# Temporary for the first-half gate projection and the timing of its transposing step, inside the opening token product of the mLSTM / pooling / memory-attention block

A Trainium2 kernel in Tile, reviewed for correctness before it was run.

## The reference

~~~python
import jax, jax.numpy as jnp
from jax import lax
import numpy as np
D_MODEL = 1024
BATCH = 1
SEQ = 2048
DEPTH = 1
CHUNK = 64
GROUP_W = 512
N_GROUPS = 3
D_MIX = N_GROUPS * GROUP_W
H_A = 4
DH_A = GROUP_W // H_A
CONV_K = 4
POOL_WINDOWS = (2, 4, 8, 16)
N_POOL = len(POOL_WINDOWS)
DC_B = GROUP_W // N_POOL
H_C = 4
DH_C = GROUP_W // H_C
N_MEM = 256
EPS = 1e-6
_SIZES = (2 * GROUP_W, GROUP_W, GROUP_W, GROUP_W, 2 * H_A, GROUP_W, GROUP_W, GROUP_W, GROUP_W)
N_IN = sum(_SIZES)
_OFFS = tuple(int(v) for v in np.cumsum(_SIZES)[:-1])
kernel_name = "hybrid_mlstm_pool_memattn_block"
def rmsnorm(x, g):
    xf = x.astype(jnp.float32)
    y = xf * lax.rsqrt(jnp.mean(xf * xf, axis=-1, keepdims=True) + EPS)
    return (y * g.astype(jnp.float32)).astype(x.dtype)
def causal_dwconv(x, w, b):
    S = x.shape[1]
    xp = jnp.pad(x, ((0, 0), (CONV_K - 1, 0), (0, 0)))
    return b + sum(xp[:, j:j + S] * w[j] for j in range(CONV_K))
def mlstm_chunkwise(q, k, v, ig, logf):
    B, S, H, D = q.shape
    NC, L = S // CHUNK, CHUNK
    to_c = lambda a: a.reshape(B, NC, L, H, D).transpose(0, 3, 1, 2, 4)
    q, k, v = to_c(q), to_c(k), to_c(v)
    ig = ig.reshape(B, NC, L, H).transpose(0, 3, 1, 2)
    logf = logf.reshape(B, NC, L, H).transpose(0, 3, 1, 2)
    b = jnp.cumsum(logf, axis=-1)
    bL = b[..., -1]
    g = bL[..., None] - b + ig
    gmax = jnp.max(g, axis=-1)
    w = jnp.exp(g - gmax[..., None])
    kv_loc = jnp.einsum('bhcld,bhcle->bhcde', k * w[..., None], v)
    n_loc = jnp.einsum('bhcld,bhcl->bhcd', k, w)
    def step(carry, inp):
        C, n, m = carry
        kv_c, n_c, bL_c, gmax_c = inp
        m_new = jnp.maximum(bL_c + m, gmax_c)
        a = jnp.exp(bL_c + m - m_new)
        bc = jnp.exp(gmax_c - m_new)
        C_new = a[..., None, None] * C + bc[..., None, None] * kv_c
        n_new = a[..., None] * n + bc[..., None] * n_c
        return (C_new, n_new, m_new), (C, n, m)
    init = (jnp.zeros((B, H, D, D), jnp.float32), jnp.zeros((B, H, D), jnp.float32),
            jnp.zeros((B, H), jnp.float32))
    mv = lambda a: jnp.moveaxis(a, 2, 0)
    _, (C_prev, n_prev, m_prev) = lax.scan(step, init, (mv(kv_loc), mv(n_loc), mv(bL), mv(gmax)))
    C_prev = jnp.moveaxis(C_prev, 0, 2)
    n_prev = jnp.moveaxis(n_prev, 0, 2)
    m_prev = jnp.moveaxis(m_prev, 0, 2)
    causal = jnp.tril(jnp.ones((L, L), dtype=bool))
    dmat = jnp.where(causal, b[..., :, None] - b[..., None, :] + ig[..., None, :], -jnp.inf)
    inter = b + m_prev[..., None]
    m_t = jnp.maximum(inter, jnp.max(dmat, axis=-1))
    s = jnp.einsum('bhcld,bhcsd->bhcls', q, k) * jnp.exp(dmat - m_t[..., None])
    a_t = jnp.exp(inter - m_t)
    num = a_t[..., None] * jnp.einsum('bhcld,bhcde->bhcle', q, C_prev) + jnp.einsum('bhcls,bhcse->bhcle', s, v)
    den = a_t * jnp.einsum('bhcld,bhcd->bhcl', q, n_prev) + jnp.sum(s, axis=-1)
    h = num / jnp.maximum(jnp.abs(den), jnp.exp(-m_t))[..., None]
    return h.transpose(0, 2, 3, 1, 4).reshape(B, S, H, D)
def mlstm_branch(qk_raw, v, o, ig, fg, conv_w, conv_b, norm_g):
    B, S, _ = v.shape
    f32 = jnp.float32
    qk = jax.nn.silu(causal_dwconv(qk_raw, conv_w, conv_b))
    q, k = jnp.split(qk, 2, axis=-1)
    q = q.astype(f32).reshape(B, S, H_A, DH_A)
    k = k.astype(f32).reshape(B, S, H_A, DH_A) * (DH_A ** -0.5)
    vh = v.astype(f32).reshape(B, S, H_A, DH_A)
    h = mlstm_chunkwise(q, k, vh, ig.astype(f32), jax.nn.log_sigmoid(fg.astype(f32)))
    h = jax.nn.sigmoid(o.astype(f32)).reshape(B, S, H_A, DH_A) * h
    h = h * lax.rsqrt(jnp.mean(h * h, axis=-1, keepdims=True) + EPS)
    h = h * norm_g.astype(f32).reshape(H_A, DH_A)
    return h.reshape(B, S, GROUP_W).astype(v.dtype)
def pool_branch(u, w, scale):
    B, S, _ = u.shape
    uf = u.astype(jnp.float32).reshape(B, S, N_POOL, DC_B)
    cs = jnp.cumsum(uf, axis=1)
    t1 = jnp.arange(1, S + 1, dtype=jnp.float32)
    pooled = []
    for gi, win in enumerate(POOL_WINDOWS):
        c = cs[:, :, gi]
        lo = jnp.pad(c, ((0, 0), (win, 0), (0, 0)))[:, :S]
        cnt = jnp.minimum(t1, float(win))[None, :, None]
        pooled.append((c - lo) / cnt)
    p = (jnp.stack(pooled, axis=2) - uf).astype(u.dtype)
    y = jnp.einsum('bsgc,gcd->bsgd', p, w).reshape(B, S, GROUP_W)
    return y * scale
def mem_attn_branch(qc, mem, mem_norm_g, w_kv):
    B, S, _ = qc.shape
    mn = rmsnorm(mem, mem_norm_g)
    kv = mn @ w_kv
    km, vm = jnp.split(kv, 2, axis=-1)
    km = km.reshape(B, N_MEM, H_C, DH_C)
    vm = vm.reshape(B, N_MEM, H_C, DH_C)
    q = qc.reshape(B, S, H_C, DH_C)
    s = jnp.einsum('bshd,bmhd->bhsm', q, km).astype(jnp.float32) * (DH_C ** -0.5)
    p = jax.nn.softmax(s, axis=-1).astype(vm.dtype)
    return jnp.einsum('bhsm,bmhd->bshd', p, vm).reshape(B, S, GROUP_W)
def setup_inputs(seed: int = 0) -> dict:
    key = jax.random.key(seed)
    ks = jax.random.split(key, 16)
    nrm = jax.random.normal
    f32 = jnp.float32
    x = nrm(ks[0], (BATCH, SEQ, D_MODEL), f32)
    mem = nrm(ks[1], (BATCH, N_MEM, D_MODEL), f32)
    norm_g = 1.0 + 0.1 * nrm(ks[2], (DEPTH, D_MODEL), f32)
    w_in = nrm(ks[3], (DEPTH, D_MODEL, N_IN), f32) * D_MODEL ** -0.5
    b_i = 0.1 * nrm(ks[4], (DEPTH, H_A), f32)
    b_f = jnp.linspace(3.0, 6.0, H_A, dtype=f32)[None, :] + 0.1 * nrm(ks[5], (DEPTH, H_A), f32)
    b_gates = jnp.concatenate([b_i, b_f], axis=-1)
    conv_w = nrm(ks[6], (DEPTH, CONV_K, 2 * GROUP_W), f32) * CONV_K ** -0.5
    conv_b = 0.02 * nrm(ks[7], (DEPTH, 2 * GROUP_W), f32)
    mlstm_norm_g = 1.0 + 0.1 * nrm(ks[8], (DEPTH, GROUP_W), f32)
    pool_w = nrm(ks[9], (DEPTH, N_POOL, DC_B, DC_B), f32) * DC_B ** -0.5
    pool_scale = 1.0 + 0.1 * nrm(ks[10], (DEPTH, GROUP_W), f32)
    mem_norm_g = 1.0 + 0.1 * nrm(ks[11], (DEPTH, D_MODEL), f32)
    w_mem_kv = nrm(ks[12], (DEPTH, D_MODEL, 2 * GROUP_W), f32) * D_MODEL ** -0.5
    w_out = nrm(ks[13], (DEPTH, D_MIX, D_MODEL), f32) * D_MIX ** -0.5
    final_norm_g = 1.0 + 0.1 * nrm(ks[14], (D_MODEL,), f32)
    return {"x": x, "mem": mem, "norm_g": norm_g, "w_in": w_in, "b_gates": b_gates,
            "conv_w": conv_w, "conv_b": conv_b, "mlstm_norm_g": mlstm_norm_g,
            "pool_w": pool_w, "pool_scale": pool_scale, "mem_norm_g": mem_norm_g,
            "w_mem_kv": w_mem_kv, "w_out": w_out, "final_norm_g": final_norm_g}
def reference(x, mem, norm_g, w_in, b_gates, conv_w, conv_b, mlstm_norm_g, pool_w, pool_scale,
              mem_norm_g, w_mem_kv, w_out, final_norm_g):
    for l in range(DEPTH):
        h = rmsnorm(x, norm_g[l])
        proj = h @ w_in[l]
        qk_raw, v, o, z_a, gates, u, z_b, qc, z_c = jnp.split(proj, _OFFS, axis=-1)
        gates = gates + b_gates[l]
        ig, fg = gates[..., :H_A], gates[..., H_A:]
        y_a = mlstm_branch(qk_raw, v, o, ig, fg, conv_w[l], conv_b[l], mlstm_norm_g[l]) * jax.nn.silu(z_a)
        y_b = pool_branch(u, pool_w[l], pool_scale[l]) * jax.nn.silu(z_b)
        y_c = mem_attn_branch(qc, mem, mem_norm_g[l], w_mem_kv[l]) * jax.nn.silu(z_c)
        x = x + jnp.concatenate([y_a, y_b, y_c], axis=-1) @ w_out[l]
    return rmsnorm(x, final_norm_g)
_drawn_inputs = setup_inputs
def setup_inputs(seed=0):
    import zlib
    import numpy as np
    out = dict(_drawn_inputs(seed))
    spreads = {}
    factors = {'conv_b': 24.902, 'mem_norm_g': 8.0, 'mlstm_norm_g': 4.166, 'pool_scale': 4.37}
    for name, (base, spread) in spreads.items():
        noise = np.random.default_rng([zlib.crc32(name.encode()), seed]).standard_normal(out[name].shape)
        drawn = base * np.exp(spread * noise) if base else spread * noise
        out[name] = __import__('jax').numpy.asarray(drawn.astype(out[name].dtype))
    for name, factor in factors.items():
        out[name] = (out[name] * factor).astype(out[name].dtype)
    return out
~~~

## The kernel before

This version deadlocked:

~~~text
DeadlockException: Deadlock detected!
Tile pwr_1516 (needed by I-1517, InstDMACopy from kernel.py::209) is waiting for a slot of tag 'pwr' (without tag= or offset=, a tile's tag is its name) of pool 'wb' (bufs=1); all of that tag's slots are held by pwr_1148.
Tile xA22_0_1101 (needed by I-1102, InstActivation from kernel.py::157) is waiting for a slot of tag 'x24' of pool 'xp' (bufs=1); all of that tag's slots are held by mhl0_583.
Tile xA22_1_1104 (needed by I-1105, InstActivation from kernel.py::157) is waiting for a slot of tag 'x25' of pool 'xp' (bufs=1); all of that tag's slots are held by mhl1_593.
Tile xA22_2_1107 (needed by I-1108, InstActivation from kernel.py::157) is waiting for a slot of tag 'x26' of pool 'xp' (bufs=1); all of that tag's slots are held by mhl2_603.
Tile xA22_3_1110 (needed by I-1111, InstActivation from kernel.py::157) is waiting for a slot of tag 'x27' of pool 'xp' (bufs=1); all of that tag's slots are held by mhl3_613.
Tile xS4_1_1059 (needed by I-1060, InstActivation from kernel.py::157) is waiting for a slot of tag 'x21' of pool 'xp' (bufs=1); all of that tag's slots are held by mwraw_916.
Tile xS4_2_1062 (needed by I-1063, InstActivation from kernel.py::157) is waiting for a slot of tag 'x22' of pool 'xp' (bufs=1); all of that tag's slots are held by mwraw_918.
[cut]
~~~

Parts that the change does not touch are left out, as marked.

~~~python
import math
from contextlib import ExitStack
import numpy as np
import concourse.bacc as bacc
import concourse.bass as bass
import concourse.tile as tile
from concourse import mybir
from concourse.bass_utils import run_bass_kernel_spmd
from concourse.masks import make_identity
F32 = mybir.dt.float32
F32R = mybir.dt.float32r
AF = mybir.ActivationFunctionType
ALU = mybir.AluOpType
AX = mybir.AxisListType
P = 128
SEQ = 2048
D = 1024
KD = D // P
NB = 4
BW = SEQ // NB
NT = SEQ // P
H = 4
GW = 512
NMEM = 256
MT = NMEM // P
KO = 3 * GW // P
WINS = (2, 4, 8, 16)
EPS = 1e-6
BIG = 1e30
SC = 1.0 / math.sqrt(P)
HL = 15
C_NG, C_MG, C_CW, C_CB, C_OG, C_RAT, NCOL = 0, 8, 16, 48, 56, 64, 128
FORMS = ("A11", "S2", "A12", "S1", "S3", "S4", "A22")
CH_ORDER = (("A11", "B11", "P", True), ("S2", "T2", "U", True), ("A12", "B21", "P", False),
            ("S1", "T1", "V", True), ("S3", "T3", "W", True), ("S4", "B22", "V", False), ("A22", "N4", "W", False))
TOK_ORDER = (("A11", "B11", "P", True), ("A12", "B21", "P", False), ("S2", "T2", "U", True),
             ("S1", "T1", "V", True), ("S3", "T3", "W", True), ("S4", "B22", "V", False), ("A22", "N4", "W", False))
FIRST_ORDER = TOK_ORDER[:2] + (TOK_ORDER[3], TOK_ORDER[2]) + TOK_ORDER[4:]
def hybrid_block(tc, xT, xn, memn, wch, wuT, wtok, wgt, wkm, wvm, wo, pw, cols, bg, gf, out):
    nc = tc.nc
    V, A, G, T = nc.vector, nc.scalar, nc.gpsimd, nc.tensor
    dma = nc.sync.dma_start
    dma_out = nc.scalar.dma_start
    NC_ = NT * H
# ... lines 45 to 47 left out
    due = []
    def later(n, fn):
        due.append((now[0] + n, fn))
    def tick():
# ... lines 52 to 59 left out
    def pool(name, bufs=1, side="left"):
        cm = tc.tile_pool(name=name, bufs=bufs, side=side, reuse_waits="tile")
# ... lines 62 to 64 left out
    with ExitStack() as outer:
        cp = outer.enter_context(tc.tile_pool(name="cp", bufs=1))
        dp = outer.enter_context(tc.tile_pool(name="dp", bufs=1, space=bass.MemoryType.DRAM))
        ps = outer.enter_context(tc.tile_pool(name="ps", bufs=2, space=bass.MemoryType.PSUM))
        def const(shape, name, dtype=F32):
            return cp.tile(shape, dtype, name=name, tag=name)
        def bank(shape, tag):
            return ps.tile(list(shape), F32, name=tag, tag=tag, bufs={"mm": 4}.get(tag, 2))
# ... lines 73 to 90 left out
        d_qk = [dp.tile([P, 4, 8, P], F32, name=f"d_qk{b}", tag=f"d_qk{b}") for b in range(NB)]
        d_y = [dp.tile([P, 4, 8, P], F32, name=f"d_y{b}", tag=f"d_y{b}") for b in range(NB)]
        d_tok = [dp.tile([4, P, 3 * GW], F32, name=f"d_t{b}", tag=f"d_t{b}") for b in range(NB)]
        d_a = dp.tile([NC_, P], F32, name="d_a", tag="d_a")
        d_e = dp.tile([NC_, P], F32, name="d_e", tag="d_e")
        d_km = dp.tile([P, 2, H, NMEM], F32, name="d_km", tag="d_km")
        d_vm = dp.tile([P, 2, MT, GW], F32, name="d_vm", tag="d_vm")
# ... lines 98 to 108 left out
        def misc(shape, name, dtype=F32, tag=None, bufs=None):
            return pools["m"].tile(shape, dtype, name=name, tag=tag or name, bufs=bufs)
        def ev(name, dtype=F32, shape=(P, BW), tag=None):
            tag = tag or (name if name in ("s1", "u2") else "e")
            return ep.tile(list(shape), dtype, name=name, tag=tag, bufs=1 if tag == "e" else 2)
        def small(shape, name):
            return pools["m"].tile(shape, F32, name=name, tag="s" + "_".join(map(str, shape)), bufs=4)
        def xslot(i, shape, name, dtype=F32):
            return xp.tile(shape, dtype, name=name, tag=f"x{i}")
# ... lines 118 to 127 left out
        def bcast(src_cols, w):
            dg = ev("dg", shape=(P, 4, P), tag="u2")
            for i in range(w):
                V.tensor_scalar(dg[:, i], ident, src_cols[:, i:i + 1], None, ALU.mult)
# ... lines 132 to 151 left out
        def x_split(f, srcs):
            fi = FORMS.index(f)
            xf[f] = []
            for k in range(4):
                t = xp.tile([P, 2, BW], F32R, name=f"x{f}_{k}", tag=f"x{4 * fi + k}")
# ... lines 157 to 176 left out
        NWF, NWR = 8, 4
        cache = {}
        class Quad:
# ... lines 180 to 188 left out
            def load(self, cols_=(0, 1)):
                if self.s and self.kept:
                    return
                B = self.raw
                if self.tok:
                    for j in range(2):
                        for h in range(2):
                            if f"B{h + 1}{j + 1}" in B or j not in cols_:
                                continue
                            t = wb.tile([P, 4, 256], F32, name="wr", tag="wr", bufs=4)
# ... lines 199 to 203 left out
                for j, ch in enumerate(js):
                    if ch is None:
                        u = wb.tile([P, D], F32, name="wr", tag="wr", bufs=4)
                        dma(u, wuT[i])
                        pwr = wb.tile([P, P], F32, name="pwr", tag="pwr")
                        dma(pwr, pw[:, i])
                    t = wb.tile([P, KD, P], F32, name="wr", tag="wr", bufs=4)
# ... lines 211 to 225 left out
            def slot(self, f):
# ... lines 227 to 229 left out
                return wb.tile([P, 2, 2, 256] if self.tok else [P, 2, 4, P], F32R, name="wf", tag=tag, bufs={"wf": NWF, "wr": NWR}[tag])
            def prep(self, f):
# ... lines 232 to 239 left out
                B = self.raw
# ... lines 241 to 243 left out
                if f == "T2":
                    t2 = wb.tile([P, 4, 256 if self.tok else P], F32, name="wt2", tag="wt2", bufs=1)
# ... lines 246 to 255 left out
                for kk in range(self.cost):
# ... lines 257 to 261 left out
                    if self.kept:
                        n = f"d_{self.kind}{self.i}{f}{kk}"
                        d = dp.tile([P, D], F32, name=n, tag=n)
                        dma(d, r32(t).rearrange("p a b c -> p (a b c)"))
                        kept.append(d)
                cache[self.kind, self.i, f] = kept
                self.views(f, out)
        quads = []
        for s in range(2):
            rest = [x for i in range(4) for x in (("qk", i), ("pool", 3 - i))] + [("att", i) for i in range(4)]
            seq = [("tok", 0)] + rest + [("tok", 2), ("tok", 1)] if s == 0 else [("tok", 1), ("tok", 0)] + rest + [("tok", 2)]
            quads += [Quad(n, s, i) for n, i in seq]
        stream = [(q, f[1]) for q in quads for f in q.order]
        state = {"next": 0, "loaded": 0, "spare": False}
        room = {"wf": NWF, "wr": 0}
        last_raw = max(i for i, q in enumerate(quads) if not (q.s and q.kept))
        spare_from = stream[7 * last_raw + 7]
        def load_upto(q):
            while state["loaded"] <= quads.index(q):
                quads[state["loaded"]].load()
                state["loaded"] += 1
        def pump(only=None):
            while state["next"] < len(stream) if only is None else state["next"] < only:
                q, f = stream[state["next"]]
                if (q, f) == spare_from and not state["spare"]:
                    state["spare"] = True
                    room["wr"] += NWR
                if room["wf"] + room["wr"] < q.cost:
                    return
                if only is None:
                    load_upto(q)
                q.prep(f)
                state["next"] += 1
                n = quads.index(q) + 1
                if n < len(quads) and f == ("N4" if q.tok else "T3"):
                    load_upto(quads[n])
        def used(q, f):
            for tag in q.held.pop(f):
                room[tag] += 1
            pump()
        def run_ch(q, d11, d12, d21, d22, done):
            banks = {}
            s1 = u2 = v = None
            for n, (xfm, wfm, acc, opens) in enumerate(q.order):
                if opens:
                    banks[acc] = bank([P, BW], "pt" if q.kind != "att" and acc in "UW" else "mm")
                pp = banks[acc]
                for k in range(4):
                    wh, wl = q.forms[wfm][k]
                    mm3(pp, wh, wl, xf[xfm][k][:, 0], xf[xfm][k][:, 1], opens and k == 0, k == 3, pin=q.kind == "att" and k == 0)
                if n == 0:
                    s1 = ev("s1")
                    A.activation(s1, pp, AF.Copy)
                elif n == 1:
                    u2 = ev("u2")
                    V.tensor_tensor(u2, pp, s1, ALU.add)
                elif n == 2:
                    if d11 is not None:
                        A.activation(d11, pp, AF.Copy)
                    done(0, pp)
                elif n == 3:
                    v = s1
                    V.tensor_tensor(v, pp, u2, ALU.add)
                elif n == 4:
                    V.tensor_tensor(d22, pp, v, ALU.add)
                    done(3, pp)
                elif n == 5:
                    V.tensor_tensor(d12, pp, u2, ALU.add)
                    done(1, pp)
                else:
                    V.tensor_tensor(d21, pp, u2, ALU.add)
                    done(2, pp)
                used(q, wfm)
                tick()
        def run_tok(q, step=None, pinned=False):
            n_, s = q.i, q.s
            func = (AF.Copy, AF.Sigmoid, AF.Silu)[n_]
            banks = {}
            s1, u2 = [None, None], [None, None]
            def store(t, i, j, bk):
                dma_out(d_tok[2 * s + i][2 * bk:2 * bk + 2, :, n_ * GW + 256 * j:n_ * GW + 256 * j + 256].rearrange("t p w -> p t w"),
                        t.rearrange("p (t w) -> p t w", t=2))
            for n, (xfm, wfm, acc, opens) in enumerate(q.order):
                if step is not None:
                    step(n)
                if opens:
                    tag = "mm" if acc in ("P", "V") else "pt"
                    banks[acc] = [bank([P, 2, 256], tag) for _ in range(2)]
                for bk in range(2):
                    pp = banks[acc][bk]
                    for r in range(2):
                        sl = slice((2 * bk + r) * P, (2 * bk + r + 1) * P)
                        for k in range(4):
                            wh, wl = q.forms[wfm][k]
                            xt = xf[xfm][k]
                            mm3(pp[:, r], xt[:, 0, sl], xt[:, 1, sl], wh, wl, opens and k == 0 and r == 0, k == 3,
                                pin=k == 0 and (opens and r == 1 or pinned and r == 0))
                    pf = pp.rearrange("p a b -> p (a b)")
                    if xfm == "A11":
                        s1[bk] = ev("s1")
                        A.activation(s1[bk], pf, AF.Copy)
                    elif xfm == "A12":
                        c11 = ev("c11", tag="u2")
                        A.activation(c11, pf, func)
                        store(c11, 0, 0, bk)
                    elif xfm in ("S2", "S1"):
                        if xfm == "S2":
                            u2[bk] = ev("u2")
                            V.tensor_tensor(u2[bk], pf, s1[bk], ALU.add)
                        if n == 3:
                            V.tensor_tensor(s1[bk], banks["V"][bk].rearrange("p a b -> p (a b)"), u2[bk], ALU.add)
                    elif xfm == "S3":
                        t = s1[bk]
                        V.tensor_tensor(t, pf, t, ALU.add)
                        if n_:
                            A.activation(t, t, func)
                        store(t, 1, 1, bk)
                    elif xfm == "S4":
                        t = ev("c12", tag="s1")
                        V.tensor_tensor(t, pf, u2[bk], ALU.add)
                        if n_:
                            A.activation(t, t, func)
                        store(t, 0, 1, bk)
                    else:
                        t = u2[bk]
                        V.tensor_tensor(t, pf, t, ALU.add)
                        if n_:
                            A.activation(t, t, func)
                        store(t, 1, 0, bk)
                    if bk == 1:
                        used(q, wfm)
                    tick()
        ga = [None]
        def gate_prod(pp, f, wt, k0, first, last):
            for k in range(4):
                w = wt[:, (k0 + k) * 16:(k0 + k) * 16 + P]
                ins = T.matmul(pp, w, xf[f][k][:, 0], start=first and k == 0, stop=False, skip_group_check=True)
                if k == 0:
                    tc.keep_in_program_order(ins)
                T.matmul(pp, w, xf[f][k][:, 1], start=False, stop=last and k == 3, skip_group_check=True)
        def gate_out(b, gs):
            def run():
                pg = bank([P, 4, 8], "aux")
                for t in range(4):
                    T.matmul(pg[:, t], gs[0:16, t * P:(t + 1) * P], e16[0:16], start=True, stop=True)
                V.tensor_tensor(gat[:, 4 * b:4 * b + 4], pg, bgb.unsqueeze(1).to_broadcast([P, 4, 8]), ALU.add)
            return run
        def gates_a(s):
            g1 = bank([P, BW], "aux")
            gate_prod(g1, "A11", wgp, 0, True, True)
            ga[0] = ev("ga")
            V.tensor_copy(ga[0][0:16], g1[0:16])
            gate_prod(g1, "A12", wgp, 4, False, True)
            gs = ev("gs", tag="u2")
            V.tensor_copy(gs[0:16], g1[0:16])
            return gate_out(2 * s, gs)
        def gates_b(s):
            g2 = bank([P, BW], "aux")
            gate_prod(g2, "S3", wgn, 0, True, False)
            gate_prod(g2, "A22", wgp, 4, False, True)
            gs = ev("gs", tag="u2")
            V.tensor_tensor(gs[0:16], g2[0:16], ga[0][0:16], ALU.add)
            return gate_out(2 * s + 1, gs)
        mhl = []
        def norm_rows(srcs, slots, sums, dst):
            rows = []
            for i, src in enumerate(srcs):
                t = xslot(slots[i], [P, D], "rows")
                dma(t, src)
                rows.append(t)
            def square(i):
                junk = xslot(SQ[i % 2], [P, D], "junk")
                if i % 2:
                    V.scalar_tensor_tensor(junk, rows[i], 1.0, rows[i], ALU.mult, ALU.mult, accum_out=sums[:, i:i + 1])
                else:
                    A.activation(junk, rows[i], AF.Square, accum_out=sums[:, i:i + 1])
            def scale():
                for j in range(0, len(srcs), 2):
                    square(j)
                    square(j + 1)
                    rsqrt_mean(dst[:, j:j + 2], sums[:, j:j + 2], 2, D)
                    for i in (j, j + 1):
                        V.tensor_scalar(rows[i], rows[i], dst[:, i:i + 1], None, ALU.mult)
            return rows, scale
        SQ = (18, 19)
        def turn_rows(pt, rows, k):
            for i, t in enumerate(rows):
                ins = T.transpose(pt[:, i * P:(i + 1) * P], t[:, k * P:(k + 1) * P], ident)
                if i == 0:
                    tc.keep_in_program_order(ins)
        def mem_load(rows):
            for i in range(4):
                pt = bank([P, 2, NMEM], "aux")
                t = xslot(24 + i, [P, 2, 2, NMEM], f"mhl{i}", F32R)
                mhl.append(t)
                for q in range(2):
                    k = 2 * i + q
                    g = col[:, C_MG + k:C_MG + k + 1]
                    turn_rows(pt[:, q], rows, k)
                    A.activation(t[:, 0, q], pt[:, q], AF.Copy, scale=g)
                    V.scalar_tensor_tensor(t[:, 1, q], pt[:, q], g, r32(t[:, 0, q]), ALU.mult, ALU.subtract)
        def turned(rows, h):
            for k in range(4):
                pt = bank([P, BW], "pt" if k % 2 else "aux")
                turn_rows(pt, rows, 4 * h + k)
                yield k, pt, col[:, C_NG + 4 * h + k:C_NG + 4 * h + k + 1]
        def block_form(y, rows, h):
            f = ("A11", "A12")[h]
            xf[f] = []
            for k, pt, g in turned(rows, h):
                t = xp.tile([P, 2, BW], F32R, name=f"x{f}_{k}", tag=f"x{4 * FORMS.index(f) + k}")
                A.activation(t[:, 0], pt, AF.Copy, scale=g)
                V.scalar_tensor_tensor(t[:, 1], pt, g, r32(t[:, 0]), ALU.mult, ALU.subtract)
                A.activation(y[0][h][k], pt, AF.Copy, scale=g)
                xf[f].append(t)
        def block_y(y, rows, h, e=None):
            for k, pt, g in turned(rows, h):
                if e is not None:
                    V.scalar_tensor_tensor(e[k], pt, g, y[1][0][k], ALU.mult, ALU.add)
                A.activation(y[1][h][k], pt, AF.Copy, scale=g)
        W, Wn = [], [0]
        def mem_raw(src, tag):
            raw = xslot(tag, [P, 2, 4 * P], "mwraw")
            dma(raw.rearrange("p a b -> p (a b)"), src)
            for i in range(2):
                W.append(raw[:, i])
        def mem_hl():
            n = Wn[0]
            Wn[0] += 1
            hi = misc([P, 4 * P], "mwh", F32R, tag=f"ye{n % 2}")
            lo = misc([P, 4 * P], "mwl", F32R, tag=f"ye{2 + n % 2}")
            A.activation(hi, W[n], AF.Copy)
            V.tensor_tensor(lo, W[n], r32(hi), ALU.subtract)
            return hi, lo
        def mem_k(h):
            pp = bank([P, NMEM], "mm")
            for half in range(2):
                hi, lo = mem_hl()
                for kk in range(4):
                    k = 4 * half + kk
                    t = mhl[k // 2]
                    sl = slice(kk * P, kk * P + P)
                    mm3(pp, hi[:, sl], lo[:, sl], t[:, 0, k % 2], t[:, 1, k % 2], k == 0, k == KD - 1, pin=kk == 0)
            hl = misc([P, 2, NMEM], "kmhl", F32R)
            A.activation(hl[:, 0], pp, AF.Copy)
            V.tensor_tensor(hl[:, 1], pp, r32(hl[:, 0]), ALU.subtract)
            dma_out(d_km[:, :, h], r32(hl))
        pvm = []
        def mem_v(q):
            if q == 0:
                pvm.extend(bank([P, GW], "aux") for _ in range(MT))
            for kk in range(2):
                hi, lo = mem_hl()
                k = 2 * q + kk
                for i in range(MT):
                    sl = slice(i * P, (i + 1) * P)
                    mm3(pvm[i], mhl[q][:, 0, kk, sl], mhl[q][:, 1, kk, sl], hi, lo, k == 0, k == KD - 1, pin=True)
            if q == 3:
                for i in range(MT):
                    hl = [misc([P, GW], "vmhl", F32R, tag=f"y10{2 * i + j}") for j in range(2)]
                    A.activation(hl[0], pvm[i], AF.Copy)
                    V.tensor_tensor(hl[1], pvm[i], r32(hl[0]), ALU.subtract)
                    for j in range(2):
                        dma_out(d_vm[:, j, i], r32(hl[j]))
        mcm, pools["m"] = pool("m0")
        y = make_y(0)
        xs = x_steps(y)
        e = xs["e"]
        rows, scale = norm_rows([xn[t * P:(t + 1) * P] for t in range(4)], (4, 5, 6, 7), ssq[:, 0:4], rt[:, 0:4])
        dma(col, cols)
        quads[0].load((0,))
        rows1, scale1 = norm_rows([xn[t * P:(t + 1) * P] for t in range(4, 8)], (12, 13, 14, 15), ssq[:, 4:8], rt[:, 4:8])
        dma(bgb, bg.partition_broadcast(P))
        wgr = misc([P, KD, 8], "wgr")
        dma(wgr, wgt)
        load_upto(quads[0])
        mrows, mscale = norm_rows([memn[i * P:(i + 1) * P] for i in range(MT)], (16, 17), ssm, rm)
        for i in range(4):
            mem_raw(wkm[i].rearrange("p a b -> p (a b)"), 20 + i)
        V.tensor_tensor(e16[0:16], ident[0:16, 0:8], ident[0:16, 8:16], ALU.add)
        V.memset(r32(wgp[:, KD * 16:]), 0.0)
        V.memset(r32(wgn[:, 4 * 16:]), 0.0)
        scale()
        pump(1)
        block_form(y, rows, 0)
        scale1()
        block_form(y, rows, 1)
        pump(2)
        wv = wgp[:, 0:KD * 16].rearrange("p (k c) -> p k c", k=KD)
        A.activation(wv[:, :, 0:8], wgr, AF.Copy)
        V.tensor_tensor(wv[:, :, 8:16], wgr, r32(wv[:, :, 0:8]), ALU.subtract)
        V.tensor_scalar(wgn[:, 0:64], r32(wgp[:, 0:64]), -1.0, None, ALU.mult)
        def first(n):
            if n == 1:
                block_y(y, rows1, 0)
            elif n == 3:
                block_y(y, rows1, 1, e)
                xs["S1"]()
            elif n == 4:
                later(6, gates_a(0))
                xs["S2"]()
            elif n == 5:
                mscale()
                mem_load(mrows)
            elif n == 6:
                mem_k(0)
            elif n == 7:
                xs["S3"]()
                mem_k(1)
            elif n == 8:
                mem_k(2)
            elif n == 9:
                mem_k(3)
                for i in range(4):
                    mem_raw(wvm[i].rearrange("p a b -> p (a b)"), 20 + i)
            elif n == 10:
                for q in range(4):
                    mem_v(q)
                xs["S4"]()
            elif n == 11:
                xs["A22"]()
        for n in range(12):
            later(n + 1, lambda n=n: first(n + 1))
        it = iter(quads)
        run_tok(next(it), pinned=True)
        later(1, gates_b(0))
        flush()
        close(mcm)
        def conv_tiles():
            return ([misc([P, 3 + 2 * BW], "text", bufs=2) for _ in range(2)],
                    [misc([P, 2 * BW], "cacc", bufs=2) for _ in range(2)])
        def conv(q, tiles=None):
            s = q.s
            ts, cs = tiles or conv_tiles()
            for j in range(2):
                V.tensor_copy(ts[j][:, 0:3], halo[:, 2 * q.i + j, 0:3])
            def finish_ch(j):
                t, jj = ts[j], 2 * q.i + j
                if s == 0:
                    V.tensor_copy(halo[:, jj, 0:3], t[:, 2 * BW:2 * BW + 3])
                w = lambda i: col[:, C_CW + 4 * jj + i:C_CW + 4 * jj + i + 1]
                c = cs[j]
                A.activation(c, t[:, 3:], AF.Identity, scale=w(3), bias=col[:, C_CB + jj:C_CB + jj + 1])
                def tap(i):
                    V.scalar_tensor_tensor(c, t[:, i:i + 2 * BW], w(i), c, ALU.mult, ALU.add)
                def end():
                    A.activation(c, c, AF.Silu)
                    for i in range(2):
                        dma_out(d_qk[2 * s + i][:, :, jj, :], c[:, i * BW:(i + 1) * BW].rearrange("p (a b) -> p a b", a=4))
                for i in range(3):
                    later(i + 1, lambda i=i: tap(2 - i))
                later(5, end)
            def done(n, pp):
                if n == 1:
                    later(1, lambda: finish_ch(1))
                if n == 2:
                    later(1, lambda: finish_ch(0))
            run_ch(q, ts[0][:, 3:3 + BW], ts[1][:, 3:3 + BW], ts[0][:, 3 + BW:], ts[1][:, 3 + BW:], done)
        def row_norms(t):
            xr = misc([P, D], "xnr")
            dma(xr, xn[t * P:(t + 1) * P])
            A.activation(xr, xr, AF.Square, accum_out=ssq[:, t:t + 1])
        def gate_stats():
            fg, ig = gat[:, :, H:2 * H], gat[:, :, 0:H]
            lf, u1, u2, igc = (small([P, NT, H], n) for n in ("lf", "u1", "u2", "igc"))
            e1, w1, l1, w2 = (small([P, NC_], n) for n in ("e1", "w1", "l1", "w2"))
            fl2 = lambda t: t.rearrange("p a b -> p (a b)")
            V.tensor_scalar(u1, fg, -1.0, None, ALU.mult)
            V.tensor_tensor(u1, u1, fg, ALU.min)
            A.activation(e1, fl2(u1), AF.Exp)
            V.tensor_scalar(w1, e1, 1.0, None, ALU.add)
            A.activation(l1, w1, AF.Ln)
            V.tensor_scalar(w2, w1, -1.0, None, ALU.add)
            V.tensor_tensor(w2, e1, w2, ALU.subtract)
            V.reciprocal(w1, w1)
            V.tensor_tensor(w2, w2, w1, ALU.mult)
            V.tensor_tensor(l1, l1, w2, ALU.add)
            V.tensor_scalar(u2, fg, 0.0, None, ALU.min)
            V.tensor_tensor(fl2(lf), fl2(u2), l1, ALU.subtract)
            V.tensor_copy(igc, ig)
            gts = [misc([NC_, 8, P], f"gts{i}", tag="usum", bufs=2) for i in range(2)]
            igT, lfT, bT, aT, cm, Am, Em, wT, fl = (gts[i // 8][:, i % 8] for i in range(9))
            rows = misc([1, 6, NC_], "rows")
            bL, gm, mn, mp_, dc = (rows[:, i] for i in range(5))
            mpc, nal = small([P, 1], "mpc"), small([P, 1], "nal")
            def s1():
                for dst, t in ((igT, igc), (lfT, lf)):
                    pt = bank([NC_, P], "aux")
                    T.transpose(pt, fl2(t), ident)
                    V.tensor_copy(dst, pt)
                V.tensor_tensor_scan(bT, ones[:NC_], lfT, 0.0, ALU.mult, ALU.add)
                V.tensor_tensor(aT, igT, bT, ALU.subtract)
                V.tensor_tensor_scan(cm, ones[:NC_], aT, -3e38, ALU.mult, ALU.max)
            def s2():
                pt = bank([1, 2, NC_], "aux")
                T.matmul(pt[:, 0], bT[:, P - 1:P], ident[:NC_, :NC_], start=True, stop=True)
                T.matmul(pt[:, 1], cm[:, P - 1:P], ident[:NC_, :NC_], start=True, stop=True)
                V.tensor_copy(rows[:, 0:2], pt)
                V.tensor_tensor(gm, gm, bL, ALU.add)
                V.memset(mp_[:, 0:H], 0.0)
                for h in range(H):
                    s = lambda r: r.rearrange("p (c h) -> p h c", h=H)[:, h]
                    V.tensor_tensor_scan(s(mn), s(bL), s(gm), 0.0, ALU.add, ALU.max)
                V.tensor_copy(mp_[:, H:], mn[:, :NC_ - H])
                V.tensor_tensor(dc, bL, mp_, ALU.add)
                V.tensor_tensor(dc, dc, mn, ALU.subtract)
            def s3():
                pt = bank([P, NC_], "aux")
                T.matmul(pt, ones[0:1], dc, start=True, stop=True)
                A.activation(decay, pt, AF.Exp)
                pt = bank([NC_, 1], "aux")
                T.matmul(pt, mp_, ones[0:1, 0:1], start=True, stop=True)
                V.tensor_copy(mpc[:NC_], pt)
                V.tensor_scalar(Am, cm, mpc[:NC_], None, ALU.max)
                A.activation(Em, Am, AF.Exp, scale=-1.0, bias=mpc[:NC_])
                V.tensor_scalar(nal[:NC_], Am[:, P - 1:P], -1.0, None, ALU.mult)
                A.activation(wT, aT, AF.Exp, bias=nal[:NC_])
                V.tensor_tensor(fl, Am, bT, ALU.add)
                A.activation(fl, fl, AF.Exp, scale=-1.0)
                V.tensor_scalar(fl, fl, math.sqrt(P), None, ALU.mult)
                dma(d_a, Am)
                dma(d_e, Em)
            def s4():
                pt = bank([P, 3, NC_], "aux")
                for i, t in enumerate((aT, wT, fl)):
                    T.transpose(pt[:, i], t, ident[:NC_, :NC_])
                V.tensor_copy(tcols, pt)
            for i, f in enumerate((s1, s2, s3, s4)):
                later(3 * i + 3, f)
        def emit_y(slot, b, pp, z):
            V.tensor_tensor(z, pp, z, ALU.mult)
            dma(d_y[b][:, :, slot, :], z.rearrange("p (a b) -> p a b", a=4))
        def attend(h, b, src, z):
            qh = misc([P, BW], "qh", F32R, bufs=2)
            ql = misc([P, BW], "ql", F32R, bufs=2)
            A.activation(qh, src, AF.Copy)
            V.tensor_tensor(ql, src, r32(qh), ALU.subtract)
            pes, pts, tt = [], [], []
            def scores(half):
                pS = bank([P, 2, NMEM], "aux")
                for i in range(2):
                    sl = slice((2 * half + i) * P, (2 * half + i + 1) * P)
                    mm3(pS[:, i], qh[:, sl], ql[:, sl], kv["k"][h][:, 0], kv["k"][h][:, 1], True, True)
                nm = small([P, 2], "nmx")
                V.tensor_reduce(nm, pS, AX.X, ALU.max)
                V.tensor_scalar(nm, nm, -SC, None, ALU.mult)
                pe = misc([P, 2, NMEM], "pe", bufs=2)
                sm = small([P, 2], "smx")
                for i in range(2):
                    A.activation(pe[:, i], pS[:, i], AF.Exp, scale=SC, bias=nm[:, i:i + 1], accum_out=sm[:, i:i + 1])
# ... lines 712 to 729 left out
            def pv():
# ... lines 731 to 734 left out
                emit_y(4 + h, b, po, z)
            later(2, lambda: scores(0))
            later(3, lambda: scores(1))
            later(5, lambda: transposes(0))
            later(6, lambda: transposes(1))
            later(8, pv)
        def attention(q):
            s, h = q.s, q.i
            zs = [misc([P, BW], "z", bufs=3) for _ in range(2)]
            q1 = ev("q1")
            def done(n, pp):
                if n == 0:
# ... lines 747 to 754 left out
        def pooling(q):
            s, g = q.s, q.i
            win = WINS[g]
            L = 2 * BW
# ... lines 759 to 764 left out
            def sums():
# ... lines 766 to 785 left out
                for i in range(n):
                    (add if i == 0 else lambda st: later(i, lambda: add(st)))(1 << i)
                later(n, diff)
                later(n + 1, end)
            def half(i):
                t = halves[0]
# ... lines 792 to 796 left out
                def out():
                    zi = z[:, i * BW:(i + 1) * BW]
                    V.tensor_tensor(zi, t[:, a:a + BW], zi, ALU.mult)
                    dma_out(d_y[2 * s + i][:, :, g, :], zi.rearrange("p (a b) -> p a b", a=4))
                later(4, out) if i == 0 else out()
            halves = [misc([P, HL + L], "usum", bufs=2)] if g == 0 else None
            def done(n, pp):
                if g == 0 and n == 0:
                    later(1, lambda: half(0))
                if g == 0 and n == 2:
                    if s == 0:
# ... lines 808 to 814 left out
                elif n == 2:
                    later(1, sums)
            run_ch(q, u[:, HL:HL + BW], z[:, 0:BW], u[:, HL + BW:], z[:, BW:], done)
        def row_norms(t):
# ... lines 819 to 821 left out
        def mixed_stage(s):
            kcm[0], kp = pool(f"kp{s}")
            kv["k0"] = kp.tile([P, 2, NMEM], F32R, name="k0", tag="k0")
# ... lines 825 to 827 left out
            if s:
                later(1, gates_a(s))
                later(1, gates_b(s))
                tick()
                gate_stats()
# ... lines 833 to 891 left out
        def prep_wo(i):
            k = korder[i]
            wl = xp.tile([P, D], F32R, name=f"wol{k}", tag=f"x{wslots[i] + 1}")
            woh[k] = xp.tile([P, D], F32R, name=f"woh{k}", tag=f"x{wslots[i]}")
            if i < 8:
                raw = xp.tile([P, D], F32, name="woraw", tag=f"x{2 - 2 * (i % 2)}")
            else:
                raw = wb.tile([P, D], F32, name="woraw", tag="wr", bufs=4)
# ... lines 900 to 909 left out
        def load_y(c):
            b, cc = divmod(c, 4)
            yraw[c] = (fp if c % 2 else xp).tile([P, 8, P], F32, name="yr", tag="yr" if c % 2 else "x0")
            dma(yraw[c], d_y[b][:, cc])
        def split_y(c):
            yr = yraw.pop(c)
            yh = xp.tile([P, 8, P], F32R, name="ybh", tag=f"x{1 + c % 2}")
            yl = (fp if c % 2 else xp).tile([P, 8, P], F32R, name="ybl", tag="ybl" if c % 2 else "x3")
# ... lines 918 to 949 left out
        gfb = fp.tile([P, D], F32, name="gfb", tag="gfb")
# ... lines 951 to 953 left out
        def st(shape, name, dtype=F32):
            return sp.tile(shape, dtype, name=name, tag=name)
        loaded, yas = {}, {}
        def load_chunk(c, dma=nc.sync.dma_start):
# ... lines 958 to 966 left out
            if c < NV:
                vts.append(sp.tile([P, H, P + 1], F32, name=f"vt{c}", tag=f"vt{c}", bufs=1))
# ... lines 969 to 974 left out
        def cell(c):
# ... lines 976 to 988 left out
            kw = sp.tile([P, H, P], F32, name="kw", tag="kw")
# ... lines 990 to 1037 left out
            def s_y():
# ... lines 1039 to 1045 left out
                yas[c] = yh, yl
            later(1, s_scores)
            if c < NT - 1:
                later(2, s_kt)
            def nums():
                s_num(0)
                s_num(1)
                s_h()
            later(3, nums)
            if c < NT - 1:
                later(4, lambda: s_kv(0))
                later(5, lambda: s_kv(1))
            later(13, s_y)
        def finish(c, xr):
            xo = st([P, D], "xo")
# ... lines 1061 to 1080 left out
        NV = 3
# ... lines 1082 to 1084 left out
        Cn = [sp.tile([P, H, P + 1], F32, name=f"Cn{i}", tag=f"Cn{i}", bufs=1) for i in range(2)]
# ... lines 1086 to 1150 left out
def kernel(**inputs):
    arrays = {f"in_{n}_dram": a for n, a in _layout(inputs).items()}
    nc = bacc.Bacc("TRN2", target_bir_lowering=False, num_devices=1, dynamic_dma_scratch_size=1024)
    args = [nc.dram_tensor(n, a.shape, mybir.dt.from_np(a.dtype), kind="ExternalInput").ap() for n, a in arrays.items()]
    out = nc.dram_tensor("out_0_dram", (SEQ, D), F32, kind="ExternalOutput").ap()
# ... lines 1156 to 1160 left out
~~~

## The change

The opening product `run_tok(next(it), pinned=True)` interleaves gate products, the memory normalisation and the memory key/value projections with its own seven matmul groups. The change takes the gate sums `gs` of the first sequence half out of the two-slot `u2` tag, which the product needs for its own partial sums, and places them in the idle operand slot `x19`. It also brings `gate_out` forward from six ticks after `gates_a(0)` to two, so that `gs` lives only briefly and its slot is free again before the S3 operands are built.

~~~diff
--- before.py
+++ after.py
@@ -411,9 +411,9 @@
             gate_prod(g1, "A11", wgp, 0, True, True)
             ga[0] = ev("ga")
             V.tensor_copy(ga[0][0:16], g1[0:16])
             gate_prod(g1, "A12", wgp, 4, False, True)
-            gs = ev("gs", tag="u2")
+            gs = ev("gs", tag="u2") if s else xslot(19, [P, BW], "gs")
             V.tensor_copy(gs[0:16], g1[0:16])
             return gate_out(2 * s, gs)
         def gates_b(s):
             g2 = bank([P, BW], "aux")
@@ -557,9 +557,9 @@
             elif n == 3:
                 block_y(y, rows1, 1, e)
                 xs["S1"]()
             elif n == 4:
-                later(6, gates_a(0))
+                later(2, gates_a(0))
                 xs["S2"]()
             elif n == 5:
                 mscale()
                 mem_load(mrows)
~~~

## The check

The check is the build for the chip, then a run in the instruction-level simulator with its race detector on. The run must end, and the outputs must be finite and agree with the reference within bounds. The ways it can end:

A. it passes
B. a data race: two accesses to the same memory (SBUF, PSUM or DRAM) that nothing orders, a PSUM bank conflict among them
C. a semaphore race: a wait that different increments can meet, or an increment or clear that is not ordered with a wait and can change what the wait sees
D. deadlock or hang: instructions wait on each other for ever, whether the build finds the cycle, the simulator stops, or the run times out
E. NaN or inf turns up in an output or on the way
F. wrong values: finite, but they differ from the reference by more than the check allows
G. a read of memory that was never written or still holds another tile's data, or an access out of bounds
H. the build refuses the kernel: no space, an operand or instruction that the hardware rules do not allow, or a check of the builder such as low-precision accumulation
I. the chip stops the program with an error

## The review, before the run

**What the old deadlock was.** `run_tok` ticks twice per form, so `first(k)` runs at tick k. `gs` took a `u2` slot at tick 4 and was read by `gate_out` at tick 10, behind the `pvm` banks of tag `aux`. `u2[1]` of form S2 could not get its slot. Bank U[1] therefore stayed full, W[1] of S3 could not open, and the pinned `mem_v` matmuls behind it stalled. Moving `gs` off `u2` cuts that ring: the two `c11` tiles leave `u2` through their stores, and `u2[0]` and `u2[1]` follow.

**The new slot, x19.** Pool `xp` has one buffer per tag. Up to tick 7, the tiles of tag `x19`, in the order the code writes them, are:
- the `junk` tiles of `scale()` and `scale1()` (odd rows, `SQ = (18, 19)`);
- `gs`, written at tick 4 by `V.tensor_copy(gs[0:16], g1[0:16])`;
- the `junk` of `mscale()`, for i = 1, at tick 5;
- `xS3_3` at tick 7.

The tick 5 user is the place that deserves the least trust. `gs` is freed only after the four matmuls `T.matmul(pg[:, t], gs[0:16, ...], ...)`. `later(2, gates_a(0))` evaluates `gates_a(0)` at once but defers those matmuls to tick 6, one tick after `mscale(); mem_load(mrows)`.

**Can gate_out overtake?** Its matmuls are not pinned, but `pg = bank([P, 4, 8], "aux")` shares a tag with the four `pt = bank([P, 2, NMEM], "aux")` of `mem_load`. Tiles of one tag are first written in code order. So `pg` comes after all four `pt` tiles, although `gs` is ready early.

**Can mem_load proceed?** `turn_rows(pt[:, q], rows, k)` transposes `mrows` after `V.tensor_scalar(rows[i], rows[i], dst[:, i:i + 1], ...)`. `dst` comes from `rsqrt_mean(dst[:, j:j + 2], sums[:, j:j + 2], 2, D)`, which needs both sums. `sums[:, 1:2]` is the `accum_out` of `square(1)`, whose output is the `junk` in `x19`. The ring is:

1. The memory `junk` waits for `gs` to leave `x19`.
2. `gs` waits for the `gate_out` matmuls into `pg`.
3. `pg` waits behind `mem_load`'s `pt` tiles in tag `aux`.
4. The first `pt` waits for scaled `mrows`.
5. Scaled `mrows` wait for `square(1)`, which is the memory `junk`.

No slot count opens this ring: `x19` has one buffer, and two `aux` buffers do not change the first-write order. The left-out body of `tick` cannot help either, because an item due at tick 6 runs after one due at tick 5. The pinned transposes of `mem_load` then hold the later pinned matmuls, so the whole opening product stops. The build should report it.

**Checked and found safe.**
- `gs` is [P, 512] fp32, 2 KiB per partition, inside a slot sized for the 4 KiB `junk` and `xS3_3`.
- Only rows 0:16 of `gs` are written and only rows 0:16 are read, so there is no unwritten read.
- `g1` keeps its bank across two groups, but each is copied out before `gate_out` runs. The second group reopens with `first=False`, so A12 accumulates onto A11 as intended.
- `ga` remains the A11-only snapshot that `gates_b` adds.
- PSUM tags `mm` 4, `aux` 2 and `pt` 2 make exactly the eight banks that the PSUM page of the Trainium skill gives.
- `gates_a(1)` and both `gates_b` calls keep `u2`, so the second half is unchanged.
- Tile generates the semaphores and the change adds no manual ones.
- The arithmetic is untouched, so numerics matter only if the build ends.

Chances: A 4%, B 0.5%, C 0.5%, D 92%, E 0.5%, F 1%, G 0.5%, H 1%, I 0%.

Forecast: D

## The result

The version deadlocked.

~~~text
DeadlockException: Deadlock detected!
Tile mwraw_922 (needed by I-923, InstDMACopy from kernel.py::485) is waiting for a slot of tag 'x21' of pool 'xp' (bufs=1); all of that tag's slots are held by mwraw_174.
Tile mwraw_924 (needed by I-925, InstDMACopy from kernel.py::485) is waiting for a slot of tag 'x22' of pool 'xp' (bufs=1); all of that tag's slots are held by mwraw_176.
Tile mwraw_926 (needed by I-927, InstDMACopy from kernel.py::485) is waiting for a slot of tag 'x23' of pool 'xp' (bufs=1); all of that tag's slots are held by mwraw_178.
Tile pwr_1516 (needed by I-1517, InstDMACopy from kernel.py::209) is waiting for a slot of tag 'pwr' (without tag= or offset=, a tile's tag is its name) of pool 'wb' (bufs=1); all of that tag's slots are held by pwr_1148.
Tile wf_647 (needed by I-648, InstActivation from kernel.py::259) is waiting for a slot of tag 'wf' (without tag= or offset=, a tile's tag is its name) of pool 'wb' (bufs=8); all of that tag's slots are held by wf_385, wf_388, wf_393, wf_396, wf_400, wf_403, wf_500, wf_503.
Tile xS3_0_729 (needed by I-730, InstActivation from kernel.py::157) is waiting for a slot of tag 'x16' of pool 'xp' (bufs=1); all of that tag's slots are held by rows_168.
Tile xS3_1_732 (needed by I-733, InstActivation from kernel.py::157) is waiting for a slot of tag 'x17' of pool 'xp' (bufs=1); all of that tag's slots are held by rows_170.
Tile mwh_742 (needed by I-744, InstActivation from kernel.py::493) is waiting for a slot of tag 'ye0' of pool 'm0' (bufs=1); all of that tag's slots are held by mwh_658.
Tile mwh_758 (needed by I-760, InstActivation from kernel.py::493) is waiting for a slot of tag 'ye1' of pool 'm0' (bufs=1); all of that tag's slots are held by mwh_674.
Tile junk_575 (needed by I-576, InstTensorScalarPtr from kernel.py::435) is waiting for a slot of tag 'x19' of pool 'xp' (bufs=1); all of that tag's slots are held by gs_525.
Tile xS4_0_1062 (needed by I-1063, InstActivation from kernel.py::157) is waiting for a slot of tag 'x20' of pool 'xp' (bufs=1); all of that tag's slots are held by mwraw_920.
If the tiles on a line above must be live at the same time, raise bufs= for their tag or give some of them another tag.
  line 1156, in kernel: with tile.TileContext(nc, schedule_with_timeline_sim=True) as tc:
~~~

## The repair

A later version passed the same check. Against the failing version:

~~~diff
--- before.py
+++ after.py
@@ -424,32 +424,31 @@
             return gate_out(2 * s + 1, gs)
         mhl = []
         def norm_rows(srcs, slots, sums, dst):
             rows = []
             for i, src in enumerate(srcs):
                 t = xslot(slots[i], [P, D], "rows")
                 dma(t, src)
                 rows.append(t)
             def square(i):
-                junk = xslot(SQ[i % 2], [P, D], "junk")
+                junk = xslot(18 + (i % 2 if len(srcs) > 2 else 0), [P, D], "junk")
                 if i % 2:
                     V.scalar_tensor_tensor(junk, rows[i], 1.0, rows[i], ALU.mult, ALU.mult, accum_out=sums[:, i:i + 1])
                 else:
                     A.activation(junk, rows[i], AF.Square, accum_out=sums[:, i:i + 1])
             def scale():
                 for j in range(0, len(srcs), 2):
                     square(j)
                     square(j + 1)
                     rsqrt_mean(dst[:, j:j + 2], sums[:, j:j + 2], 2, D)
                     for i in (j, j + 1):
                         V.tensor_scalar(rows[i], rows[i], dst[:, i:i + 1], None, ALU.mult)
             return rows, scale
-        SQ = (18, 19)
         def turn_rows(pt, rows, k):
             for i, t in enumerate(rows):
                 ins = T.transpose(pt[:, i * P:(i + 1) * P], t[:, k * P:(k + 1) * P], ident)
                 if i == 0:
                     tc.keep_in_program_order(ins)
         def mem_load(rows):
             for i in range(4):
                 pt = bank([P, 2, NMEM], "aux")
                 t = xslot(24 + i, [P, 2, 2, NMEM], f"mhl{i}", F32R)
~~~

## Which parts matter

Each of these was run through the same check:

- only the part of the repair at lines 433 to 433 (from `junk = xslot(SQ[i % 2], [P, D], "junk")`) of the failing version: passed the check

## Why

**Code order.** Pool `xp` has one buffer per tag. `gates_a(0)` runs inside `first(4)`: the expression `later(2, gates_a(0))` evaluates it at once and defers only the returned `run` of `gate_out`, from tick 4 to tick 6. So `gs` takes `x19` before the memory `junk` does, through `gs = ev("gs", tag="u2") if s else xslot(19, [P, BW], "gs")`. Later in code order, at tick 5, come `mscale()` and `mem_load(mrows)`. The matmuls of `gate_out`, the only readers of `gs`, come last.

**The named wait.** In `mscale()`, `square(1)` asks for `junk = xslot(SQ[i % 2], [P, D], "junk")`. With `SQ = (18, 19)` and i = 1 this is `x19` again. The tool says so: `junk_575`, needed by an InstTensorScalarPtr at line 435 (the odd branch's `scalar_tensor_tensor`), waits for `x19`, "held by gs_525". The holder is the earlier tile, the waiter the later one.

**Why gs is not released.** The rest of the ring comes from the code:

1. `gate_out` writes `pg = bank([P, 4, 8], "aux")`. Tiles of one tag are first written in code order, so `pg` follows the four `pt = bank([P, 2, NMEM], "aux")` of `mem_load`.
2. The first `pt` is written by transposes of the scaled `mrows`.
3. That scaling uses `rsqrt_mean(dst[:, j:j + 2], sums[:, j:j + 2], 2, D)`, which needs both sums.
4. The second sum is the `accum_out` of `square(1)`, the instruction that waits for `x19`.

**The other lines are consequences.**
- The memory rows stay in `x16` and `x17` (`rows_168`, `rows_170`), so `xS3_0` and `xS3_1` wait.
- `mhl` is never filled, so the `mem_k` matmuls cannot run. `mwh_658` and `mwh_674` keep `ye0` and `ye1`, and `mwh_742` and `mwh_758` wait.
- The raw key weights in `x21` to `x23` are not consumed, so the second load of raw weights waits. In `x20` that load did get its slot, and there `xS4_0` waits behind `mwraw_920`.
- The opening product runs with `pinned=True`. Its pinned matmuls that follow the pinned transposes of `mem_load` stop, and all eight `wf` slots stay held.
- `pwr_1516` waits for a later stage of the same stalled stream.

**The repair.** Only line 433 matters, and its run alone passed. `18 + (i % 2 if len(srcs) > 2 else 0)` gives the four-row calls the same slots as before, and puts both memory `junk` tiles in `x18`. For its slot the second now waits only for the first, whose only use is as the output of the ScalarE Square. `square(1)` no longer depends on `gs`, so the rows are scaled, the `pt` tiles are written, `pg` follows and `gs` is freed. `xS3_3` then takes `x19`; nothing that frees `gs` needs it.

This is a cure: the edge is gone. `junk` is written and never read, so no value changes. Deleting `SQ = (18, 19)` is clean-up of a name no longer used; the passing part left it in.

**Not settled.** The message names neither `pg` nor tag `aux`, so steps 1 to 4 rest on the code and the first-write rule. The body of `tick` is left out; the reading takes it that work due at tick 5 runs before work due at tick 6. Drawing `gs` from a slot that no tile before `gate_out` needs might serve as well: not run.

## On a chip

The build stops with the exception, so no program exists that could run on a chip. The wait is circular in the order the code fixes and is no mere objection of a checker: engines made to honour those waits would stall for ever. This rests on the tool message and the code; nothing was run on hardware.

## The review in hindsight

The forecast was right, and so was the cause. The deciding step was to list the users of tag `x19` up to tick 7 in code order and to find the memory `junk` between `gs` and its reader. The second was to note of `gate_out` that "Its matmuls are not pinned" and that they still cannot overtake, because `pg` shares `aux` with the `pt` tiles of `mem_load`. The tool then printed the first edge of that ring: `junk_575` waiting for `gs_525`.

One flaw is real. The paragraph "What the old deadlock was" states a ring through `u2` as fact. The printed part of the old message has no line about `u2` and is cut off, so that account is an inference from the code and should have been marked as one. The forecast does not rest on it. The line "No slot count opens this ring" is also too broad: a second buffer for `x19` would remove the first wait of the ring; that was not run.

## What to carry to other kernels

When a temporary moves into a borrowed slot of a one-buffer tag, list every tile of that tag in code order, scratch outputs that nobody reads included. If another user stands between the temporary's write and its last read, follow what that user feeds. Follow also the tags of the tiles that the last reader writes: first-write order within a PSUM tag can place that reader behind the blocked work although no data joins them. Here moving one unread scratch tile to a neighbouring slot was enough.
